# Attention/gate buffer divided into per-group tagged tiles, with a new PSUM bank plan, DMA order and step order for the three fast-product channel sets

A Trainium2 kernel in Tile, reviewed for correctness before it was run.

## The reference

~~~python
import math
import jax, jax.numpy as jnp
from jax import lax
import numpy as np
D_MODEL = 2048
BATCH = 1
SEQ = 256
DEPTH = 1
N_HEADS = 16
QK_NOPE_DIM = 128
ROPE_DIM = 64
V_HEAD_DIM = 128
Q_LORA_RANK = 512
KV_LORA_RANK = 512
MLA_WIDTH = N_HEADS * V_HEAD_DIM
CONV_WIDTH = D_MODEL
CONV_K = 3
ROPE_THETA = 10000.0
RMS_EPS = 1e-6
BLOCK_Q = 128
IN_SPLIT = [
    Q_LORA_RANK,
    KV_LORA_RANK,
    ROPE_DIM,
    MLA_WIDTH,
    CONV_WIDTH,
    CONV_WIDTH,
    CONV_WIDTH,
    CONV_WIDTH,
    D_MODEL,
    D_MODEL,
]
IN_TOTAL = sum(IN_SPLIT)
kernel_name = "hybrid_mla_shortconv_gated_merge"
def _rmsnorm(x, g):
    xf = x.astype(jnp.float32)
    r = lax.rsqrt(jnp.mean(xf * xf, axis=-1, keepdims=True) + RMS_EPS)
    return (xf * r * g.astype(jnp.float32)).astype(x.dtype)
def _rope_tables(positions):
    inv_freq = ROPE_THETA ** (-jnp.arange(0, ROPE_DIM, 2, dtype=jnp.float32) / ROPE_DIM)
    ang = positions.astype(jnp.float32)[..., None] * inv_freq
    return jnp.cos(ang), jnp.sin(ang)
def _apply_rope(x, cos, sin):
    xf = x.astype(jnp.float32)
    x1, x2 = jnp.split(xf, 2, axis=-1)
    out = jnp.concatenate([x1 * cos - x2 * sin, x1 * sin + x2 * cos], axis=-1)
    return out.astype(x.dtype)
def _causal_mla_attention(q_nope, q_rope, k_nope, k_rope, v):
    b, s, h, _ = q_nope.shape
    nb = s // BLOCK_Q
    scale = 1.0 / math.sqrt(QK_NOPE_DIM + ROPE_DIM)
    qn_blocks = q_nope.reshape(b, nb, BLOCK_Q, h, QK_NOPE_DIM).transpose(1, 0, 2, 3, 4)
    qr_blocks = q_rope.reshape(b, nb, BLOCK_Q, h, ROPE_DIM).transpose(1, 0, 2, 3, 4)
    key_pos = jnp.arange(s, dtype=jnp.int32)
    def one_block(args):
        qn, qr, blk = args
        sc = (jnp.einsum('bqhd,bkhd->bhqk', qn, k_nope)
              + jnp.einsum('bqhr,bkr->bhqk', qr, k_rope)).astype(jnp.float32) * scale
        q_pos = blk * BLOCK_Q + jnp.arange(BLOCK_Q, dtype=jnp.int32)
        mask = key_pos[None, :] <= q_pos[:, None]
        sc = jnp.where(mask[None, None], sc, -jnp.inf)
        p = jax.nn.softmax(sc, axis=-1).astype(v.dtype)
        return jnp.einsum('bhqk,bkhd->bqhd', p, v)
    out = lax.map(one_block, (qn_blocks, qr_blocks, jnp.arange(nb, dtype=jnp.int32)))
    return out.transpose(1, 0, 2, 3, 4).reshape(b, s, h, V_HEAD_DIM)
def setup_inputs(seed: int = 0) -> dict:
    key = jax.random.key(seed)
    ks = jax.random.split(key, 16)
    f32 = jnp.float32
    def w(k, shape, fan_in):
        return jax.random.normal(k, shape, f32) * (fan_in ** -0.5)
    def gain(k, n):
        return 1.0 + 0.02 * jax.random.normal(k, (n,), f32)
    x = jax.random.normal(ks[0], (BATCH, SEQ, D_MODEL), f32)
    start = jax.random.randint(ks[1], (BATCH, 1), 0, 1024, dtype=jnp.int32)
    positions = start + jnp.arange(SEQ, dtype=jnp.int32)[None, :]
    return {
        "x": x,
        "positions": positions,
        "pre_norm_g": gain(ks[2], D_MODEL),
        "w_in": w(ks[3], (D_MODEL, IN_TOTAL), D_MODEL),
        "q_a_norm_g": gain(ks[4], Q_LORA_RANK),
        "w_q_b": w(ks[5], (Q_LORA_RANK, N_HEADS * (QK_NOPE_DIM + ROPE_DIM)), Q_LORA_RANK),
        "kv_a_norm_g": gain(ks[6], KV_LORA_RANK),
        "w_kv_b": w(ks[7], (KV_LORA_RANK, N_HEADS * (QK_NOPE_DIM + V_HEAD_DIM)), KV_LORA_RANK),
        "conv_w": w(ks[8], (CONV_K, CONV_WIDTH), CONV_K),
        "w_o_mla": w(ks[9], (MLA_WIDTH, D_MODEL), MLA_WIDTH),
        "w_o_conv": w(ks[10], (CONV_WIDTH, D_MODEL), CONV_WIDTH),
        "w_out": w(ks[11], (D_MODEL, D_MODEL), D_MODEL),
        "post_norm_g": gain(ks[12], D_MODEL),
    }
def reference(x, positions, pre_norm_g, w_in, q_a_norm_g, w_q_b, kv_a_norm_g, w_kv_b,
              conv_w, w_o_mla, w_o_conv, w_out, post_norm_g):
    b, s, _ = x.shape
    cos, sin = _rope_tables(positions)
    for _layer in range(DEPTH):
        h = _rmsnorm(x, pre_norm_g)
        proj = jnp.einsum('bsd,de->bse', h, w_in)
        cuts = [int(c) for c in np.cumsum(IN_SPLIT)[:-1]]
        (q_a, c_kv, k_rope, z_mla, c_in, b_gate, c_gate, z_conv,
         g_mla, g_conv) = jnp.split(proj, cuts, axis=-1)
        q = jnp.einsum('bsr,re->bse', _rmsnorm(q_a, q_a_norm_g), w_q_b)
        q = q.reshape(b, s, N_HEADS, QK_NOPE_DIM + ROPE_DIM)
        q_nope, q_rope = q[..., :QK_NOPE_DIM], q[..., QK_NOPE_DIM:]
        kv = jnp.einsum('bsr,re->bse', _rmsnorm(c_kv, kv_a_norm_g), w_kv_b)
        kv = kv.reshape(b, s, N_HEADS, QK_NOPE_DIM + V_HEAD_DIM)
        k_nope, v = kv[..., :QK_NOPE_DIM], kv[..., QK_NOPE_DIM:]
        q_rope = _apply_rope(q_rope, cos[:, :, None, :], sin[:, :, None, :])
        k_rope = _apply_rope(k_rope, cos, sin)
        attn = _causal_mla_attention(q_nope, q_rope, k_nope, k_rope, v)
        attn = attn.reshape(b, s, MLA_WIDTH) * jax.nn.silu(z_mla)
        y_mla = jnp.einsum('bse,ed->bsd', attn, w_o_mla)
        u = c_gate * c_in
        u_pad = jnp.pad(u, ((0, 0), (CONV_K - 1, 0), (0, 0)))
        conv = sum(conv_w[k] * u_pad[:, k:k + s] for k in range(CONV_K))
        y_conv = jnp.einsum('bse,ed->bsd', b_gate * conv * jax.nn.silu(z_conv), w_o_conv)
        merged = jax.nn.sigmoid(g_mla) * y_mla + jax.nn.sigmoid(g_conv) * y_conv
        out = jnp.einsum('bsd,de->bse', merged, w_out)
        x = x + _rmsnorm(out, post_norm_g)
    return x
_drawn_inputs = setup_inputs
def setup_inputs(seed=0):
    import zlib
    import numpy as np
    out = dict(_drawn_inputs(seed))
    spreads = {}
    factors = {'q_a_norm_g': 8.0, 'kv_a_norm_g': 8.0, 'post_norm_g': 4.103}
    for name, (base, spread) in spreads.items():
        noise = np.random.default_rng([zlib.crc32(name.encode()), seed]).standard_normal(out[name].shape)
        drawn = base * np.exp(spread * noise) if base else spread * noise
        out[name] = __import__('jax').numpy.asarray(drawn.astype(out[name].dtype))
    for name, factor in factors.items():
        out[name] = (out[name] * factor).astype(out[name].dtype)
    return out
~~~

## The kernel before

This version passed the check below.

Parts that the change does not touch are left out, as marked.

~~~python
import math
from contextlib import ExitStack
import numpy as np
import concourse.bass as bass
import concourse.tile as tile
from concourse import mybir
from concourse._compat import with_exitstack
from concourse.masks import make_causal_mask, make_identity
F32 = mybir.dt.float32
F32R = mybir.dt.float32r
I32 = mybir.dt.int32
AF = mybir.ActivationFunctionType
ALU = mybir.AluOpType
PSUM = bass.MemoryType.PSUM
P = 128
S = 256
NT = S // P
D = 2048
KD = D // P
H = 16
DN = 128
DR = 64
DV = 128
R = 512
KR = R // P
HG = 2
NG = H // HG
HV = 4
NV = H // HV
EPS = 1e-6
SCALE = 1.0 / math.sqrt(DN + DR)
MASKED = -3e38
LOWEST = -3.4e38
UNIT = 2048
LINE = 32
HALF = UNIT // 2
SQ = S // 4
XW = S + R
PV = {}
# ... lines 40 to 46 left out
PV_N = _at
# ... lines 48 to 61 left out
FINE = _parts_exact(9, 7)
COARSE = _parts_exact(16, 3)
_terms = [(2.0**29 * c, 0, c) for c in FINE] + [(2.0**14 * c, 1, c) for c in FINE]
TERMS = [(w, c) for m, w, c in sorted(_terms, reverse=True) if m > 2.0**-29]
@with_exitstack
def tile_layer(ctx: ExitStack, tc: tile.TileContext, xw, w0, xb, x, pos, pvec, post_g, wc, wz, wcv, wkr, wqk, wqr, wv, cwr, wsq, out):
    nc = tc.nc
    def matmul(*a, **kw):
        return tc.keep_in_program_order(nc.tensor.matmul(*a, **kw))
    const = ctx.enter_context(tc.tile_pool(name="const", bufs=1))
    top = ctx.enter_context(tc.tile_pool(name="top", bufs=1, side="right"))
    ssq = top.tile([P, NT, LINE // 2], F32, name="ssq")
    part = top.tile([P, LINE], F32, name="part")[:, :NT]
    row_s = [top.tile([P, LINE], F32, name=f"fss{t}")[:, :1] for t in range(NT)]
    row_r = [top.tile([P, LINE], F32, name=f"frr{t}")[:, :1] for t in range(NT)]
    ident = top.tile([P, P], F32, name="ident")
    top.tile([P, 184 - P], F32, name="top_pad")
    wpool = ctx.enter_context(tc.tile_pool(name="wpool", bufs=1))
    psum = ctx.enter_context(tc.tile_pool(name="psum", bufs=1, space=PSUM))
    dram = ctx.enter_context(tc.tile_pool(name="dram", bufs=1, space=bass.MemoryType.DRAM))
    plan = []
    def add(ap, width=UNIT):
        plan.append((ap, width))
        return len(plan) - 1
    u_qa = [add(xw[i - 3] if i > 2 else None, 2 * XW) for i in range(KD // 2)]
    u_ckv = [add(wc[k]) for k in range(4)]
    u_kr = add(wkr, HALF)
    u_gate, u_head, u_grp = [[0] * 4 for _ in range(NV)], [[[] for _ in range(4)] for _ in range(H)], {}
    SETS = (1, 2, 3)
    set_unit, set_at = {}, {}
    SLOTS = (
        (("V5", "Q1"), (("q", 2),), ("V6",), ("V3", ("q", 3))),
        (("V7", "Q2"), (("p", 2),), ("V4",), (("p", 3),)),
    )
    set_raw = {"Q1": ("p", 0), "V3": ("q", 1), "Q2": ("p", 1)}
    made = {h: [] for h in range(H)}
    for h in range(H):
        g, second = divmod(h, HG)
        if g + 1 < NG:
            made[h].append(("a" if second else "r", g + 1))
    first = [("a", 0), ("r", 0), ("v", 0)]
    order = []
    for h in range(H):
        if h % HV == 0:
            order += [("z", 4 * (h // HV) + i) for i in range(3)]
            order += [("v", h // HV)] if h else []
            order += [("z", 4 * (h // HV) + 3)]
        order += (first if h == 0 else []) + [(h, 0), (h, 1), (h, 2)] + made[h] + [(h, 3)]
    for i, j in order:
# ... lines 111 to 127 left out
    PART = (0, 2, 1, 3)
# ... lines 129 to 147 left out
    def load_raw(i):
        if made_here(i):
            return
        ap, w = plan[i]
        t = early.get(i)
        if t is None:
            t = wpool.tile([P, UNIT], F32, name=f"raw{i}", tag="raw", bufs=3)
        if i == 0:
            pieces = [(S, XW, w0), (XW, 2 * XW, xb[0])]
        elif i in (1, 2):
            pieces = [(j * XW, (j + 1) * XW, xb[2 * i - 1 + j]) for j in range(2)]
        elif i in u_first:
            pieces = []
        else:
            pieces = [(0, w, ap)]
        for a, b, piece in pieces:
            d = nc.sync.dma_start(out=t[:, a:b], in_=piece)
            if i >= u_first[0]:
                tc.keep_in_program_order(d)
        raws[i] = t
        if i == u_qa[5]:
            tc.keep_in_program_order(nc.sync.dma_start(out=tables_pi, in_=pos))
        if i == u_ckv[1]:
            for t in range(NT):
                tc.keep_in_program_order(nc.sync.dma_start(out=x_tok[t], in_=x[:, t, :]))
    def split_unit(i):
        if made_here(i):
            splits[i] = split_sum(*set_unit[i])
            return
        t, w = raws.pop(i), plan[i][1]
        parts = []
        if i == u_kr:
            t = t[:, :w].rearrange("p (k c) -> p k c", k=KD)
            for h in range(2):
                both = wpool.tile([P, HALF], F32R, name=f"whi{i}_{h}", tag="whi", bufs=5)
# ... lines 183 to 188 left out
        if i <= u_qa[-1]:
            hi, lo = (wpool.tile([P, HALF], F32R, name=f"{o}{i}", tag=o, bufs=5) for o in ("whi", "wlo"))
            for j in range(2):
                k, o = 2 * i + j, j * XW
                src = x_first if k == 0 else t[:, o : o + S]
                split_scaled(x_both, src, k)
                split_act(hi[:, j * R : (j + 1) * R], lo[:, j * R : (j + 1) * R], t[:, o + S : o + XW], True)
            splits[i] = [(hi, lo)]
            return
        for h in range(0, w, HALF):
            n = min(HALF, w - h)
            if i == u_out[3, 2]:
                both = spool.tile([P, 2, HALF], F32R, name=f"whl{i}_{h}", tag=LAST[len(last_parts)], bufs=1)
                last_parts.append(both)
                hi, lo = both[:, 0, :], both[:, 1, :]
            else:
                hi = wpool.tile([P, HALF], F32R, name=f"whi{i}_{h}", tag="whi", bufs=5)
                lo = wpool.tile([P, HALF], F32R, name=f"wlo{i}_{h}", tag="wlo", bufs=5)
            split_act(hi[:, :n], lo[:, :n], t[:, h : h + n], i in (u_head[0][1][0][1], *u_first, *u_d[0][2][:2]), i in (u_grp["r", 0], u_grp["v", 0], u_head[0][0][0][1]))
            parts.append((hi, lo))
        splits[i] = parts
    def ahead(i, raw=3, split=1):
        while done["raw"] < raw_end(i, raw):
            load_raw(done["raw"])
            done["raw"] += 1
        if any(u in set_unit for u in (i, i + 1)):
            split = 2
        while done["split"] < min(i + 1 + split, done["end"]):
            while done["raw"] <= done["split"]:
                load_raw(done["raw"])
                done["raw"] += 1
            split_unit(done["split"])
            done["split"] += 1
    def take(i):
        ahead(i)
        return pieces(splits.pop(i))
    def pieces(parts):
        def piece(j, n):
            o = j * n
            h, o = o // HALF, o % HALF
            return parts[h][0][:, o : o + n], parts[h][1][:, o : o + n]
        return piece
    def bank(name, tag="mm", bufs=3):
        return psum.tile([P, 512], F32, name=name, tag=tag, bufs=bufs)
    def product(ps, a, b, first, last, **kw):
        (ah, al), (bh, bl) = a, b
        matmul(ps, ah, bh, start=first, stop=False, **kw)
        matmul(ps, ah, bl, start=False, stop=False, **kw)
        matmul(ps, al, bh, start=False, stop=last, **kw)
    def products(items, **kw):
        for ps, (ah, al), (bh, _), first, _ in items:
            matmul(ps, ah, bh, start=first, stop=False, **kw)
            matmul(ps, al, bh, start=False, stop=False, **kw)
        for ps, (ah, _), (_, bl), _, last in items:
            matmul(ps, ah, bl, start=False, stop=last, **kw)
    def first_parts(blocks):
        for ps, w, both, first, _ in blocks:
# ... lines 246 to 256 left out
    pv = const.tile([P, -(-PV_N // LINE) * LINE + S], F32, name="pv")
# ... lines 258 to 262 left out
    const.tile([P, P], F32, name="place")
    mhalf = const.tile([P, 1], F32, name="mhalf")
    nc.gpsimd.memset(mhalf[:, :], -0.5)
    hpi = const.tile([P, 1], F32, name="hpi")
    nc.gpsimd.memset(hpi[:, :], math.pi / 2)
    warm = const.tile([P, 1], F32, name="warm")
# ... lines 269 to 273 left out
    const.tile([P, LINE - 8 + 112 + P], F32, name="const_pad")
    r_x = const.tile([P, S], F32, name="r_x")
    r_both = const.tile([P, LINE], F32, name="r_both")
    nc.gpsimd.memset(r_both[:, :], 0.0)
    r_col, r_sq = r_both[:, :NT], r_both[:, NT : 2 * NT]
    main = ctx.enter_context(ExitStack())
    hp = main.enter_context(tc.tile_pool(name="hp", bufs=1, reuse_waits="tile"))
    def both_tile(n, i):
        return hp.tile([P, 4, 2 * S], F32R, name=f"{n}_both{i}", tag=f"both{i}", bufs=1)
# ... lines 283 to 288 left out
    x_both = Both("x")
    fstack = ctx.enter_context(ExitStack())
    fp = fstack.enter_context(tc.tile_pool(name="fp", bufs=1, side="right"))
    at_f = fp.tile([P, H, S], F32, name="at_f")
    cv_f = fp.tile([P, KD // 2, S], F32, name="cv_f")
    def other_half(name, shape, dt):
        return fp.tile(shape, dt, name=name, tag="other", bufs=1)
    x_half = other_half("x_half", [P, UNIT], F32)
    bstack = ctx.enter_context(ExitStack())
    bp = bstack.enter_context(tc.tile_pool(name="bp", bufs=1, side="right"))
    estack = main.enter_context(ExitStack())
    early_pool = estack.enter_context(tc.tile_pool(name="early_pool", bufs=1))
    lstack = ctx.enter_context(ExitStack())
    lp = lstack.enter_context(tc.tile_pool(name="lp", bufs=1, side="right"))
    qa = lp.tile([P, KR, 2 * S], F32R, name="qa")
    ckv = lp.tile([P, KR, 2 * S], F32R, name="ckv")
    cos_t = bp.tile([P, S], F32, name="cos_t")
    sin_t = bp.tile([P, S], F32, name="sin_t")
    kr = bp.tile([P, 2, S], F32R, name="kr")
    mask = bp.tile([P, 3 * P], F32, name="mask")
    nc.gpsimd.memset(mask[:, :], 0.0)
    for o in (0, 2 * P):
        make_causal_mask(nc, mask[:, o : o + P], mask_val=MASKED)
    lat_f = {n: at_f[:, 4 * i : 4 * i + 4, :].rearrange("p (t k) s -> p t (k s)", t=NT) for i, n in enumerate(("qa", "ckv"))}
    kr_f, kr_g = at_f[:, 8, :], at_f[:, 9, :]
    x_tok = [cv_f[:, :, :].rearrange("p k s -> p (k s)"), x_half[:, :]]
    n = 2 * XW // S
    early[u_qa[3]], early[u_qa[4]] = x_tok[0][:, : 2 * XW], x_half[:, : 2 * XW]
    early[u_qa[5]] = at_f[:, H - n :, :].rearrange("p k s -> p (k s)")
    def temp(name, shape=(P, S), dt=F32, bufs=2, tag=None):
        tag, n = tag or name.rstrip("0123456789_"), shape[-1]
        if n % LINE == 0:
            return bp.tile(list(shape), dt, name=name, tag=tag, bufs=bufs)
        return bp.tile([P, -(-n // LINE) * LINE], dt, name=name, tag=tag, bufs=bufs)[:, :n]
    def turned(src, via, n, far=None, queue=nc.gpsimd):
# ... lines 324 to 326 left out
        if far is None:
            far = dram.tile([P, P * n], F32, name="far", tag=f"far{n}", bufs=4)[:, :]
# ... lines 329 to 362 left out
    def input_norm():
# ... lines 364 to 371 left out
        far = dram.tile([NT, S // NT], F32, name="far_r")
# ... lines 373 to 392 left out
    def tables():
        pi = tables_pi
        y, n1, n2, r = (temp(f"ta_{n}", (P, SQ), bufs=1) for n in "ymnr")
        def scale(*a, **kw):
            tc.keep_in_program_order(nc.gpsimd.tensor_scalar(*a, **kw))
        def minus(*a):
# ... lines 399 to 456 left out
    def latent_norm(name, pss, then=None):
# ... lines 458 to 466 left out
        far = dram.tile([P, NT * R], F32, name=f"far_{name}")
# ... lines 468 to 474 left out
    def latent_split(name, both, g):
        f = lat_f[name].rearrange("p t (i k x) -> p k t i x", i=4, k=KR)
        for k in range(KR):
            hi, lo = (both[:, k, o : o + S].rearrange("p (t i x) -> p t i x", t=NT, i=4) for o in (0, S))
# ... lines 479 to 482 left out
    table_parts = tables()
    ps_q = [bank(f"qa{t}") for t in range(NT)]
    for i in range(KD // 2):
        ahead(u_qa[i], raw=3 + len(early), split=0)
        if i == 0:
            next(table_parts)
        w = take(u_qa[i])
        for j in range(2):
            latent_products(ps_q, 2 * i + j, w, j)
    ps_c = [bank(f"ckv{t}", **({"tag": "x", "bufs": 1} if t else {})) for t in range(NT)]
    for i in range(4):
        w = take(u_ckv[i])
        for k4 in range(4):
            latent_products(ps_c, 4 * i + k4, w, k4)
        if i == 1:
            r_come = input_norm()
            qa_come = latent_norm("qa", ps_q, r_come)
        if i == 3:
            next(table_parts)
            qa_come()
    ahead(u_kr)
    w = splits.pop(u_kr)
    ps = bank("kr")
    for k in range(KD):
        matmul(ps[:, :], w[k // 8][:, k % 8], x_both[:, k, :], start=k == 0, stop=k == KD - 1)
    ckv_come = latent_norm("ckv", ps_c)
    tc.keep_in_program_order(nc.scalar.activation(warm[:, :], mhalf[:, :], AF.Sigmoid))
    next(table_parts)
# ... lines 511 to 514 left out
    def key_rope():
        rows(kr_f)
        rope(kr_f, kr_f, True)
        split_act(kr[:, 0, :], kr[:, 1, :], kr_f)
    def pair(name, shape, bufs=1):
        return [temp(f"{name}_{n}", shape, F32R, bufs, tag=f"{name}_{n}") for n in ("hi", "lo")]
    groups = {}
    def narrow(names, w, j, src, kws=({}, {})):
        pss = [bank(n, **kw) for n, kw in zip(names, kws)]
        blocks = [
            (ps, w((j + i) * KR + k, P), src[:, k, :], k == 0, k == KR - 1)
            for i, ps in enumerate(pss) for k in range(KR)
        ]
        first_parts(blocks)
        def rest():
            second_parts(blocks)
            for ps in pss:
                f = temp("f")
                whole(f[:, :], ps)
                yield f
        return rest
    def group_a(g, together=False):
        w = take(u_grp["a", g])
        q = narrow([f"qn{g}_{j}" for j in range(HG)], w, 0, qa)
        keys = lambda: narrow([f"kn{g}_{j}" for j in range(HG)], w, HG, ckv, ({}, {"tag": "st", "bufs": 1}))
        k = keys() if together else None
        yield
        qn, kn = pair("qn", (P, HG, S)), temp("kn", (P, 2, HG, S), F32R, 1)
        fs = q()
        if g == 0:
            fs = list(fs)
            ahead(u_grp["v", 0])
        for j, f in enumerate(fs):
            split_act(qn[0][:, j, :], qn[1][:, j, :], f[:, :])
        for j, f in enumerate((k or keys())()):
            split_act(kn[:, 0, j, :], kn[:, 1, j, :], f[:, :])
        groups["a", g] = qn, kn
    def group_r(g):
        kw = {} if g else {"tag": "cv", "bufs": 2}
        rest = narrow([f"qr{g}"], take(u_grp["r", g]), 0, qa, (kw,))
        yield
        qr = temp("qr", (P, HG, S), F32R)
        (f,) = rest()
        rope(f[:, :], f[:, :])
        for j in range(HG):
            own, other = (slice(DR * i, DR * i + DR) for i in (j, 1 - j))
            split_act(qr[own, j, :], qr[other, j, :], f[own, :], g == 0)
        groups["r", g] = qr
    def group_v(v):
        vv = pair("vv", (P, NT, HV * DV))
        w = take(u_grp["v", v])
        for t in range(NT):
            ps = bank(f"vv{v}_{t}", **({"tag": "cv", "bufs": 2} if v else {}))
            for k in range(KR):
                c = [ckv[:, k, o + t * P : o + (t + 1) * P] for o in (0, S)]
                product(ps[:, :], c, w(k, HV * DV), k == 0, k == KR - 1)
            split_act(vv[0][:, t, :], vv[1][:, t, :], ps[:, :], v == 0)
        groups["v", v] = vv
# ... lines 573 to 579 left out
    def scores(h):
        (qn, kn), qr = groups["a", h // HG], groups["r", h // HG]
        j = h % HG
        sc, wide_sc = bank(f"sc{h}", tag="st", bufs=1), bank(f"sw{h}")
        t0, t1 = slice(0, P), slice(P, S)
        mm = matmul
        o = sc[:, :S].rearrange("p (i k) -> p i k", i=2)
        mm(o, qn[0][:, j, t0], kn[:, :, j, :P], start=True, stop=False)
        mm(sc[:, :P], qn[1][:, j, t0], kn[:, 0, j, :P], start=False, stop=False)
        mm(o, qr[:, j, t0], kr[:, :, :P], start=False, stop=True)
        o = wide_sc[:, :].rearrange("p (i k) -> p i k", i=2)
        mm(o, qn[0][:, j, t1], kn[:, :, j, :], start=True, stop=False)
        mm(wide_sc[:, :S], qn[1][:, j, t1], kn[:, 0, j, :], start=False, stop=False)
        mm(o, qr[:, j, t1], kr[:, :, :], start=False, stop=True)
        return lambda behind: softmax(h, sc, wide_sc, behind)
    def softmax(h, sc, wide_sc, behind):
        if h == 0:
            temp("pad", (P, 4 * LINE), bufs=1)
# ... lines 598 to 631 left out
    def values(h, pt):
        vv = groups["v", h // HV]
        j = h % HV
        o = bank(f"o{h}", tag="o", bufs=1)
        vs = slice(j * DV, (j + 1) * DV)
        both = o[:, :].rearrange("p (i q) -> p i q", i=2)
        mm = matmul
        mm(both, vv[0][:, 0, vs], pt[:, :, :S], start=True, stop=False)
        yield
        mm(o[:, :S], vv[1][:, 0, vs], pt[:, 0, :S], start=False, stop=False)
        mm(o[:, P:S], vv[1][:, 1, vs], pt[:, 0, S:], start=False, stop=False)
        mm(both[:, :, P:], vv[0][:, 1, vs], pt[:, :, S:], start=False, stop=True)
        at = at_t[:, h // HV, :, :].rearrange("p t (i k x) -> p t i k x", i=4, k=HV)[:, :, :, j, :]
        f = temp("f")
        whole(f[:, :], o)
        nc.vector.tensor_tensor(at, f[:, :].rearrange("p (t i x) -> p t i x", t=NT, i=4), at, op=ALU.mult)
    at_t = at_f[:, :, :].rearrange("p (v t k) s -> p v t (k s)", v=NV, t=NT)
    far_cv, far_m = (
        [dram.tile([P, NT * 512], F32, name=f"far_{n}{g}") for g in range(4)] for n in ("cv", "m")
    )
    z_ps = {}
    def quarter(pss, w, i, first=(0, 0), ts=range(NT), **kw):
        for t in ts:
            for k4 in range(4):
                k = 4 * i + k4
                a = [x_both[:, k, o + t * P : o + (t + 1) * P] for o in (0, S)]
                product(pss[t][:, :], a, w(k4, 512), first[t] is not None and k == 4 * first[t], k == KD - 1, **(kw if first[t] is None else {}))
    def gates(v, i):
        if i == 0:
            z_ps["now"] = [bank(f"z{v}_{t}") for t in range(NT)]
        quarter(z_ps["now"], take(u_gate[v][i]), i)
    def gates_done(v):
        for t in range(NT):
            ps, g, r = z_ps["now"][t], at_t[:, v, t, :], r_col[:, t : t + 1]
            now = nc.scalar.activation(g, ps[:, :], AF.Silu, scale=r)
            if v == 0:
                tc.keep_in_program_order(now)
    def gates_turn(v, t):
        g = at_t[:, v, t, :]
        go, come = turned(g, temp("cw", (P, 512), bufs=2), 4)
        go()
        return lambda: come(g)
# ... lines 674 to 677 left out
    def channels(h, i):
        if h // 4 in SETS and h % 4 < 2:
            for what, u in u_head[h][i]:
                set_step(h // 4, what, take(u))
            return
        if i == 0:
            cv_ps["now"] = [bank(f"cv{h}_{t}", tag="cv", bufs=2) for t in range(NT)]
        quarter(cv_ps["now"], take(u_head[h][i][0][1]), i)
        if h == H - 2 and i in (0, 2):
            u = u_first[i // 2]
            tc.keep_in_program_order(nc.sync.dma_start(out=early[u][:, :], in_=plan[u][0]))
        if i == 3:
            if h == H - 1:
                ahead(u_first[0])
                split_branch(2)
            channels_done(*divmod(h, 4))
    set_ps, set_res, set_part = {}, {}, {}
    room = early_pool.tile([P, 3 * HALF], F32, name="room")
    set_t = room[:, :UNIT]
    at_slot = at_f[:, :, :].rearrange("p (v k) s -> p v (k s)", v=NV)
    def set_s(j):
        return [room[:, UNIT:], at_slot[:, 3 if j < 3 else 0, :]]
    def set_load(j):
        tc.keep_in_program_order(nc.sync.dma_start(out=set_t, in_=wcv[4 * j + 1, 0]))
        for i, part in enumerate(set_s(j)):
            tc.keep_in_program_order(nc.sync.dma_start(out=part, in_=wcv[4 * j, 0][:, i * HALF : (i + 1) * HALF]))
    def set_add(dst, src):
        tc.keep_in_program_order(nc.gpsimd.dma_start(out=dst, in_=src, accum_op=ALU.add))
    def set_add_t(j):
        set_add(set_t, wcv[4 * j, 0])
    def set_add_s(j, i):
        set_add(set_s(j)[i], wcv[4 * j, 1][:, i * HALF : (i + 1) * HALF])
    def set_form(n, i):
        if "now" not in set_part:
            set_part["now"] = other_half("set_forms", [P, 2, 4, 2, P], F32R)
        nc.sync.dma_start(
            out=set_part["now"][:, i].rearrange("p k j c -> p (k j c)").bitcast(F32), in_=far_form[n][:, : 8 * P]
        )
    def split_sum(j, name):
        if name == "V6":
            while done["raw"] <= set_at[j, "V3"]:
                load_raw(done["raw"])
                done["raw"] += 1
            nc.vector.tensor_tensor(set_t, set_t, raws[set_at[j, "V3"]][:, :], op=ALU.add)
        halves = set_s(j) if name == "V7" else [set_t[:, :HALF], set_t[:, HALF:]]
        parts = []
        for h, half in enumerate(halves):
            hi = wpool.tile([P, HALF], F32R, name=f"chi{j}_{name}_{h}", tag="whi", bufs=5)
            lo = wpool.tile([P, HALF], F32R, name=f"clo{j}_{name}_{h}", tag="wlo", bufs=5)
            split_act(hi[:, :], lo[:, :], half)
            parts.append((hi, lo))
        return parts
    SET_BANK = {"X": ("x", 1), "Y": ("cv", 2), "Z": ("cv", 2), "W": ("cv", 2)}
    def set_bank(j, b):
        if (j, b) not in set_ps:
            tag, bufs = SET_BANK[b]
            set_ps[j, b] = bank(f"set{j}_{b}", tag=tag, bufs=bufs)
        return set_ps[j, b]
    def set_product(j, f, b, w):
        first = (j, b) not in set_ps
        ps = set_bank(j, b)
        for k in range(4):
            if f in ("5", "3", "6", "7"):
                a = [set_part["now"][:, f in ("6", "7"), k, i, :] for i in range(2)]
            else:
                i, t = {"11": (0, 0), "12": (1, 0), "22": (1, 1)}[f]
                a = [x_both[:, 4 * i + k, o + t * P : o + (t + 1) * P] for o in (0, S)]
# ... lines 745 to 750 left out
    def set_step(j, what, w):
        if what == "Q1":
            set_product(j, "11", "X", w)
            set_copy(j, "a", "X", temp("cg", (P, 512), bufs=1)[:, :])
        elif what == "V5":
            set_product(j, "5", "Z", w)
            set_copy(j, "c", "Z", cv_t(j, 1))
            set_form("3", 0)
        elif what == "V6":
            set_product(j, "6", "X", w)
            set_copy(j, "b", "X", cv_t(j, 0))
            set_form("7", 1)
            set_add(set_t, wcv[4 * j + 1, 1])
        elif what == "V3":
            set_product(j, "3", "Z", w)
        elif what == "V7":
# ... lines 767 to 842 left out
    cv_w = bp.tile([P, NT, 512], F32, name="cv_w")
    KH = KD // 2
    FORMS = ("11", "5", "6", "7", "22", "3", "12")
    far_form = {n: dram.tile([P, KH * 2 * P], F32, name=f"far_form{n}") for n in FORMS}
# ... lines 847 to 886 left out
    def bring_form(n):
        tc.keep_in_program_order(
            nc.sync.dma_start(
                out=form[n][:, :, :, :].rearrange("p k j c -> p (k j c)").bitcast(F32), in_=far_form[n][:, :]
            )
        )
# ... lines 893 to 896 left out
    def score(h, later=False):
        made_here = scores(h)
        def rest():
            ps_by_head[h], come = made_here(later)
            coming.append(come)
        return rest if later else rest()
    def form_step(h, i):
        if h < H - 2:
            for _ in range((3, 2, 2)[i] if h < 3 else 1):
                next(form_steps)
        j = h // 4 + 1
        if h % 4 == 3 and j in SETS:
            if i == 0:
                set_load(j)
            elif i == 1:
                set_add_t(j)
            else:
                set_form("5", 0)
                set_form("6", 1)
    far_at = dram.tile([P, HALF], F32, name="far_at")
    m_raw = []
    def turned_unit(far, both, first, tag=None, queue=nc.sync):
        box = []
        def load():
            name = f"turned_{both.name}{first}"
            if tag:
                t = spool.tile([P, UNIT], F32, name=name, tag=tag, bufs=1)
            else:
                t = wpool.tile([P, UNIT], F32, name=name, tag="raw", bufs=3)
            for i, f in enumerate(far):
                tc.keep_in_program_order(queue.dma_start(out=t[:, i * 1024 : (i + 1) * 1024], in_=f[:, :]))
            box.append(t)
# ... lines 929 to 936 left out
        return [[load if i == 0 else None, split(i), None, None] for i in range(len(far))]
    def split_turned(src, both, t, keep=False):
        ts, lo = slice(t * P, (t + 1) * P), slice(t * P + S, (t + 1) * P + S)
        split_act(quarters(both[:, :, ts]), quarters(both[:, :, lo]), by_rows(src, 4), keep)
    class Late(list):
        def __init__(self, name, make):
            list.__init__(self, [None] * 4)
            self.name, self.make = name, make
        def __getitem__(self, i):
            if list.__getitem__(self, i) is None:
                self[i] = self.make(i)
            return list.__getitem__(self, i)
    at_b, cv_b = (Late(n, lambda i, n=n: both_tile(n, i)) for n in ("at", "cv"))
    def split_branch(i):
        for t in range(NT):
            split_turned(at_t[:, i, t, :], at_b[i], t, True)
    cv_u = [u for a, b in ((0, 2), (2, 4)) for u in turned_unit(far_cv[a:b], cv_b, a)]
    for h in range(H):
        v, at = divmod(h, HV)
        if h == H - 2:
            estack.close()
            lstack.close()
            mstack = ctx.enter_context(ExitStack())
            fleft = main.enter_context(tc.tile_pool(name="fleft", bufs=1, reuse_waits="tile"))
            form["11"] = fleft.tile([P, KH, 2, P], F32R, name="form_11", tag="f11", bufs=1)
            for u in range(2):
                early[u_first[u]] = sums["rt", u] = fleft.tile([P, UNIT], F32, name=f"first_rt{u}", tag=f"rt{u}", bufs=1)
            mvp = mstack.enter_context(tc.tile_pool(name="mvp", bufs=1))
            tap = taps(3, (1, 0), [[mvp.tile([P, 512], F32, name=f"mv_{d}") for d in (1, 2)], None])
            next(tap)
        if at == 0:
            for i in range(4):
                gates(v, i)
# ... lines 970 to 985 left out
                elif v and i == 3:
                    next(tap)
                if v in SETS and i in (1, 3):
                    set_add_s(v, i // 2)
            if not v:
                latent_split("ckv", ckv, "kv_g")
            gates_done(v)
            if v:
                arrive()
        if h == 0:
            ahead(u_grp["r", 0])
            for i in first:
                finish_all(make(*i))
        if at == 2:
            score(h)
        if h == 6 and 3 in SETS:
            tc.keep_in_program_order(nc.sync.dma_start(out=far_at[:, :], in_=at_slot[:, 0, :]))
        if h == H - 2 and 3 in SETS:
            tc.keep_in_program_order(nc.sync.dma_start(out=at_slot[:, 0, :], in_=far_at[:, :]))
        channels(h, 0)
        form_step(h, 0)
        if v and at == 0 or h == H - 1:
            next(tap)
        if h == 0:
            score(h)
        if at in (1, 3) and h < H - 1:
            arrive()
        if at == 0:
            coming.append(gates_turn(v, 0))
        channels(h, 1)
        if at == 0:
            arrive()
            coming.append(gates_turn(v, 1))
# ... lines 1019 to 1077 left out
    wides = right.enter_context(tc.tile_pool(name="wides", bufs=1, side="right", reuse_waits="tile"))
    spool = right.enter_context(tc.tile_pool(name="spool", bufs=1, side="right", reuse_waits="tile"))
    LAST = ("f5", "f6")
    last_parts = []
    def form_tile(pool, n):
        return pool.tile([P, KH, 2, P], F32R, name=f"form_{n}", tag=f"f{n}", bufs=1)
    def sum_tile(name, tag, u):
        pool = fleft if tag == "rt" else spool
        return pool.tile([P, UNIT], F32, name=name, tag=f"{tag}{u}", bufs=1)
# ... lines 1087 to 1096 left out
    def wide(name, tag, bufs=1):
        return wides.tile([P, 512], F32, name=name, tag=tag, bufs=bufs)
    kept = {}
    def keep(key, t):
        kept[key] = dram.tile([P, 512], F32, name="kept_" + "_".join(map(str, key)))
        tc.keep_in_program_order(nc.sync.dma_start(out=kept[key][:, :], in_=t[:, :]))
    def again(key, t):
        tc.keep_in_program_order(nc.gpsimd.dma_start(out=t[:, :], in_=kept[key][:, :]))
    seq, pending, now = [], {}, [0]
    def later(n, fn):
        pending.setdefault(now[0] + n, []).append(fn)
    def unit(load=None, split=None, mm=None, after=None):
        seq.append([load, split, mm, after])
    blocks_begun = [0]
    def plain_banks(name):
        odd = blocks_begun[0] % 2
        blocks_begun[0] += 1
        return [bank(f"{name}_{t}", **({"tag": "x", "bufs": 1} if odd and t else {})) for t in range(NT)]
    def plain(i, pss, both, kk, after=None):
        def load():
            if done["raw"] <= i:
                load_raw(i)
                done["raw"] += 1
        def split():
# ... lines 1121 to 1123 left out
            return pieces(splits.pop(i))
        def mm(w):
            if kk == 0:
                pss.extend(plain_banks(f"sq{i}"))
# ... lines 1128 to 1176 left out
    def paired(i, n, c, combine):
# ... lines 1178 to 1186 left out
        def split(name, u, src, plus, then):
            def go():
# ... lines 1189 to 1195 left out
                for h in range(2):
                    hi = wpool.tile([P, HALF], F32R, name=f"shi{i}_{name}{u}_{h}", tag="whi", bufs=5)
                    lo = wpool.tile([P, HALF], F32R, name=f"slo{i}_{name}{u}_{h}", tag="wlo", bufs=5)
# ... lines 1199 to 1203 left out
            return go
        def mm(b, f, u, first, last):
            tag, bufs = {"X": ("st", 1), "Z": ("cv", 2), "Y": ("o", 1)}[b]
            def go(w):
# ... lines 1208 to 1269 left out
    ORDER = ("Q1", "V5", "V6", "V7", "V3", "V4", "Q2")
# ... lines 1271 to 1278 left out
    M_TAGS = ("f7", "f3", "f22", "f12")
    m_b = Late("m", lambda i: spool.tile([P, 4, 2 * S], F32R, name=f"m_both{i}", tag=M_TAGS[i], bufs=1))
# ... lines 1281 to 1302 left out
    def last_fetches():
        area = spool.tile([P, UNIT], F32, name="m3_area", tag="f6", bufs=1)
# ... lines 1305 to 1318 left out
    AHEAD = 8
# ... lines 1320 to 1364 left out
    last_m = m_load[2][0]
    def out_products(pss, w, kk, ts=range(NT), first=False, last=False, **kw):
        products([
            (
# ... lines 1369 to 1373 left out
    set_t = spool.tile([P, UNIT], F32, name="set_t", tag="rb0", bufs=1)
# ... lines 1375 to 1379 left out
    def split_set(name, src):
        parts = []
        for h in range(2):
            hi = wpool.tile([P, HALF], F32R, name=f"ohi_{name}_{h}", tag="whi", bufs=5)
            lo = wpool.tile([P, HALF], F32R, name=f"olo_{name}_{h}", tag="wlo", bufs=5)
# ... lines 1385 to 1400 left out
    def form_split(n, src):
        if n in ("5", "7"):
            set_forms["57"] = set_forms.get("57") or spool.tile([P, 2, 4, 2, P], F32R, name="m_form57", tag="rc1", bufs=1)
            f = set_forms["57"][:, "57".index(n)]
        else:
            set_forms["63"] = set_forms.get("63") or spool.tile([P, 2, 4, 2, P], F32R, name="m_form63", tag="rb1", bufs=1)
# ... lines 1407 to 1415 left out
    def make_63():
# ... lines 1417 to 1420 left out
        form_split("3", a12)
    def set_form(f, k):
        if f in set_forms:
            return set_forms[f][:, k, 0, :], set_forms[f][:, k, 1, :]
        i, t = {"11": (0, 0), "12": (1, 0), "22": (1, 1)}[f]
        return [m_b[i][:, k, o + t * P : o + (t + 1) * P] for o in (0, S)]
    BANKS = {"X": ("st", 1), "Y": ("o", 1), "Z": ("cv", 2), "W": ("cv", 2)}
# ... lines 1428 to 1442 left out
    def out_block(c, t, ps):
        cs = slice(512 * c, 512 * c + 512)
        junk = op.tile([P, 512], F32, name=f"junk{c}_{t}", tag="junk", bufs=2)
# ... lines 1446 to 1469 left out
    def finish_by_two(t, ps):
# ... lines 1471 to 1475 left out
        dg = op.tile([P, P], F32, name="dg")
        tc.keep_in_program_order(nc.scalar.activation(dg[:, :], ident[:, :], AF.Copy, scale=rr[:, 0:1]))
        o = op.tile([P, 512], F32, name="o_fin")
# ... lines 1479 to 1495 left out
    def col_step(kk, after=None):
        def mm(w):
            set_bank("W")
            out_products([set_ps["Z"], set_ps["W"]], w, kk, (1,), first=kk == 2, last=kk == 3)
# ... lines 1500 to 1519 left out
    def last_pass(t, b, after):
        def go():
            if not last:
                last.extend(split_plan(u_out[3, kk]) for kk in (2, 3))
            return last
        def mm(ws):
            for kk, w in zip((2, 3), ws):
                out_products([set_ps[b]] * NT, w, kk, (t,), last=kk == 3, skip_group_check=True)
# ... lines 1528 to 1567 left out
    for j, (_, mm, after) in enumerate(steps):
# ... lines 1569 to 1572 left out
        if j == 4:
            main.close()
            op = ctx.enter_context(tc.tile_pool(name="op", bufs=1))
            xr = op.tile([P, NT, D], F32, name="xr")
            og = op.tile([P, NT, D], F32, name="og")
            gb = op.tile([P, D], F32, name="gb")
            set_7 = op.tile([P, UNIT], F32, name="set_7")
# ... lines 1580 to 1591 left out
def kernel(x, positions, pre_norm_g, w_in, q_a_norm_g, w_q_b, kv_a_norm_g, w_kv_b,
# ... lines 1593 to 1614 left out
    cols = {
        "pre_g": _feat(arr(pre_norm_g)), "q_g": _feat(arr(q_a_norm_g)), "kv_g": _feat(arr(kv_a_norm_g)),
        "freq": np.tile(freq, 4)[:, None],
# ... lines 1618 to 1648 left out
    for name, a in arrays.items():
        ins[f"{name}_dram"] = a
        args.append(
            nc.dram_tensor(f"{name}_dram", a.shape, mybir.dt.from_np(a.dtype), kind="ExternalInput").ap()
        )
    args.append(nc.dram_tensor("out_dram", (S, D), F32, kind="ExternalOutput").ap())
# ... lines 1655 to 1659 left out
~~~

## The change

The change splits the single attention/gate buffer into four separately tagged tiles. Groups that are idle can then lend their space to the set sums and to form "3", and groups 0 and 1 are parked in DRAM and brought back at the end. One "mm" bank becomes a "y" bank. The set steps are reordered, forms "3" and "6" are kept over sets where possible, and the weight loads from the first gate on are issued in program order.

~~~diff
--- before.py
+++ after.py
@@ -89,9 +89,9 @@
     u_gate, u_head, u_grp = [[0] * 4 for _ in range(NV)], [[[] for _ in range(4)] for _ in range(H)], {}
     SETS = (1, 2, 3)
     set_unit, set_at = {}, {}
     SLOTS = (
-        (("V5", "Q1"), (("q", 2),), ("V6",), ("V3", ("q", 3))),
+        (("V5", ("q", 2)), ("Q1", "V3"), ("V6",), (("q", 3),)),
         (("V7", "Q2"), (("p", 2),), ("V4",), (("p", 3),)),
     )
     set_raw = {"Q1": ("p", 0), "V3": ("q", 1), "Q2": ("p", 1)}
     made = {h: [] for h in range(H)}
@@ -161,9 +161,9 @@
         else:
             pieces = [(0, w, ap)]
         for a, b, piece in pieces:
             d = nc.sync.dma_start(out=t[:, a:b], in_=piece)
-            if i >= u_first[0]:
+            if i >= u_gate[0][0]:
                 tc.keep_in_program_order(d)
         raws[i] = t
         if i == u_qa[5]:
             tc.keep_in_program_order(nc.sync.dma_start(out=tables_pi, in_=pos))
@@ -206,8 +206,10 @@
                 lo = wpool.tile([P, HALF], F32R, name=f"wlo{i}_{h}", tag="wlo", bufs=5)
             split_act(hi[:, :n], lo[:, :n], t[:, h : h + n], i in (u_head[0][1][0][1], *u_first, *u_d[0][2][:2]), i in (u_grp["r", 0], u_grp["v", 0], u_head[0][0][0][1]))
             parts.append((hi, lo))
         splits[i] = parts
+        if i in set_unit and set_unit[i][1] == "V3":
+            sum_raw(t)
     def ahead(i, raw=3, split=1):
         while done["raw"] < raw_end(i, raw):
             load_raw(done["raw"])
             done["raw"] += 1
@@ -227,9 +229,9 @@
             o = j * n
             h, o = o // HALF, o % HALF
             return parts[h][0][:, o : o + n], parts[h][1][:, o : o + n]
         return piece
-    def bank(name, tag="mm", bufs=3):
+    def bank(name, tag="mm", bufs=2):
         return psum.tile([P, 512], F32, name=name, tag=tag, bufs=bufs)
     def product(ps, a, b, first, last, **kw):
         (ah, al), (bh, bl) = a, b
         matmul(ps, ah, bh, start=first, stop=False, **kw)
@@ -288,9 +290,13 @@
             return self.tiles[k // 4][p, k % 4, s]
     x_both = Both("x")
     fstack = ctx.enter_context(ExitStack())
     fp = fstack.enter_context(tc.tile_pool(name="fp", bufs=1, side="right"))
-    at_f = fp.tile([P, H, S], F32, name="at_f")
+    def at_tile(name, v, shape=(P, HALF), dt=F32):
+        return fp.tile(list(shape), dt, name=name, tag=f"at{v}", bufs=1)
+    at_now = [at_tile(f"at_{v}", v) for v in range(NV)]
+    def at_t(v):
+        return at_now[v][:, :].rearrange("p (t c) -> p t c", t=NT)
     cv_f = fp.tile([P, KD // 2, S], F32, name="cv_f")
     def other_half(name, shape, dt):
         return fp.tile(shape, dt, name=name, tag="other", bufs=1)
     x_half = other_half("x_half", [P, UNIT], F32)
@@ -308,14 +314,14 @@
     mask = bp.tile([P, 3 * P], F32, name="mask")
     nc.gpsimd.memset(mask[:, :], 0.0)
     for o in (0, 2 * P):
         make_causal_mask(nc, mask[:, o : o + P], mask_val=MASKED)
-    lat_f = {n: at_f[:, 4 * i : 4 * i + 4, :].rearrange("p (t k) s -> p t (k s)", t=NT) for i, n in enumerate(("qa", "ckv"))}
-    kr_f, kr_g = at_f[:, 8, :], at_f[:, 9, :]
+    lat_f = {n: at_t(i) for i, n in enumerate(("qa", "ckv"))}
+    kr_f, kr_g = at_now[2][:, :S], at_now[2][:, S : 2 * S]
     x_tok = [cv_f[:, :, :].rearrange("p k s -> p (k s)"), x_half[:, :]]
-    n = 2 * XW // S
+    room = early_pool.tile([P, 3 * HALF], F32, name="room")
     early[u_qa[3]], early[u_qa[4]] = x_tok[0][:, : 2 * XW], x_half[:, : 2 * XW]
-    early[u_qa[5]] = at_f[:, H - n :, :].rearrange("p k s -> p (k s)")
+    early[u_qa[5]] = room[:, : 2 * XW]
     def temp(name, shape=(P, S), dt=F32, bufs=2, tag=None):
         tag, n = tag or name.rstrip("0123456789_"), shape[-1]
         if n % LINE == 0:
             return bp.tile(list(shape), dt, name=name, tag=tag, bufs=bufs)
@@ -488,9 +494,9 @@
             next(table_parts)
         w = take(u_qa[i])
         for j in range(2):
             latent_products(ps_q, 2 * i + j, w, j)
-    ps_c = [bank(f"ckv{t}", **({"tag": "x", "bufs": 1} if t else {})) for t in range(NT)]
+    ps_c = [bank(f"ckv{t}", tag="xy"[t], bufs=1) for t in range(NT)]
     for i in range(4):
         w = take(u_ckv[i])
         for k4 in range(4):
             latent_products(ps_c, 4 * i + k4, w, k4)
@@ -534,10 +540,14 @@
                 yield f
         return rest
     def group_a(g, together=False):
         w = take(u_grp["a", g])
-        q = narrow([f"qn{g}_{j}" for j in range(HG)], w, 0, qa)
-        keys = lambda: narrow([f"kn{g}_{j}" for j in range(HG)], w, HG, ckv, ({}, {"tag": "st", "bufs": 1}))
+        cv2 = {"tag": "cv", "bufs": 2}
+        h = HG * g - 1
+        q = narrow([f"qn{g}_{j}" for j in range(HG)], w, 0, qa, ({}, {}) if g else (cv2, cv2))
+        in_set = h // 4 in SETS and h % 4 < 2
+        kws = (cv2, cv2) if in_set else ({"tag": "y", "bufs": 1}, {"tag": "st", "bufs": 1})
+        keys = lambda: narrow([f"kn{g}_{j}" for j in range(HG)], w, HG, ckv, kws)
         k = keys() if together else None
         yield
         qn, kn = pair("qn", (P, HG, S)), temp("kn", (P, 2, HG, S), F32R, 1)
         fs = q()
@@ -549,10 +559,9 @@
         for j, f in enumerate((k or keys())()):
             split_act(kn[:, 0, j, :], kn[:, 1, j, :], f[:, :])
         groups["a", g] = qn, kn
     def group_r(g):
-        kw = {} if g else {"tag": "cv", "bufs": 2}
-        rest = narrow([f"qr{g}"], take(u_grp["r", g]), 0, qa, (kw,))
+        rest = narrow([f"qr{g}"], take(u_grp["r", g]), 0, qa)
         yield
         qr = temp("qr", (P, HG, S), F32R)
         (f,) = rest()
         rope(f[:, :], f[:, :])
@@ -579,9 +588,10 @@
                 pass
     def scores(h):
         (qn, kn), qr = groups["a", h // HG], groups["r", h // HG]
         j = h % HG
-        sc, wide_sc = bank(f"sc{h}", tag="st", bufs=1), bank(f"sw{h}")
+        sc = bank(f"sc{h}", tag="st", bufs=1)
+        wide_sc = bank(f"sw{h}", **({"tag": "y", "bufs": 1} if h and h % HV == 0 else {}))
         t0, t1 = slice(0, P), slice(P, S)
         mm = matmul
         o = sc[:, :S].rearrange("p (i k) -> p i k", i=2)
         mm(o, qn[0][:, j, t0], kn[:, :, j, :P], start=True, stop=False)
@@ -640,13 +650,12 @@
         yield
         mm(o[:, :S], vv[1][:, 0, vs], pt[:, 0, :S], start=False, stop=False)
         mm(o[:, P:S], vv[1][:, 1, vs], pt[:, 0, S:], start=False, stop=False)
         mm(both[:, :, P:], vv[0][:, 1, vs], pt[:, :, S:], start=False, stop=True)
-        at = at_t[:, h // HV, :, :].rearrange("p t (i k x) -> p t i k x", i=4, k=HV)[:, :, :, j, :]
+        at = at_t(h // HV).rearrange("p t (i k x) -> p t i k x", i=4, k=HV)[:, :, :, j, :]
         f = temp("f")
         whole(f[:, :], o)
         nc.vector.tensor_tensor(at, f[:, :].rearrange("p (t i x) -> p t i x", t=NT, i=4), at, op=ALU.mult)
-    at_t = at_f[:, :, :].rearrange("p (v t k) s -> p v t (k s)", v=NV, t=NT)
     far_cv, far_m = (
         [dram.tile([P, NT * 512], F32, name=f"far_{n}{g}") for g in range(4)] for n in ("cv", "m")
     )
     z_ps = {}
@@ -661,14 +670,14 @@
             z_ps["now"] = [bank(f"z{v}_{t}") for t in range(NT)]
         quarter(z_ps["now"], take(u_gate[v][i]), i)
     def gates_done(v):
         for t in range(NT):
-            ps, g, r = z_ps["now"][t], at_t[:, v, t, :], r_col[:, t : t + 1]
+            ps, g, r = z_ps["now"][t], at_t(v)[:, t, :], r_col[:, t : t + 1]
             now = nc.scalar.activation(g, ps[:, :], AF.Silu, scale=r)
             if v == 0:
                 tc.keep_in_program_order(now)
     def gates_turn(v, t):
-        g = at_t[:, v, t, :]
+        g = at_t(v)[:, t, :]
         go, come = turned(g, temp("cw", (P, 512), bufs=2), 4)
         go()
         return lambda: come(g)
     cv_slots = cv_f[:, :, :].rearrange("p (j t k) s -> p j t (k s)", j=2, t=NT)
@@ -691,13 +700,14 @@
                 ahead(u_first[0])
                 split_branch(2)
             channels_done(*divmod(h, 4))
     set_ps, set_res, set_part = {}, {}, {}
-    room = early_pool.tile([P, 3 * HALF], F32, name="room")
     set_t = room[:, :UNIT]
-    at_slot = at_f[:, :, :].rearrange("p (v k) s -> p v (k s)", v=NV)
+    spare = {}
     def set_s(j):
-        return [room[:, UNIT:], at_slot[:, 3 if j < 3 else 0, :]]
+        if j not in spare:
+            spare[j] = at_tile(f"set_s{j}", (2, 0, 1)[j - 1])
+        return [room[:, UNIT:], spare[j][:, :]]
     def set_load(j):
         tc.keep_in_program_order(nc.sync.dma_start(out=set_t, in_=wcv[4 * j + 1, 0]))
         for i, part in enumerate(set_s(j)):
             tc.keep_in_program_order(nc.sync.dma_start(out=part, in_=wcv[4 * j, 0][:, i * HALF : (i + 1) * HALF]))
@@ -706,29 +716,36 @@
     def set_add_t(j):
         set_add(set_t, wcv[4 * j, 0])
     def set_add_s(j, i):
         set_add(set_s(j)[i], wcv[4 * j, 1][:, i * HALF : (i + 1) * HALF])
-    def set_form(n, i):
+    def form_slot(n):
+        if n == "3":
+            return set_part["3"][:, :, :, :]
         if "now" not in set_part:
             set_part["now"] = other_half("set_forms", [P, 2, 4, 2, P], F32R)
-        nc.sync.dma_start(
-            out=set_part["now"][:, i].rearrange("p k j c -> p (k j c)").bitcast(F32), in_=far_form[n][:, : 8 * P]
+        return set_part["now"][:, n == "6"]
+    def set_form(n, at=None):
+        if at is not None:
+            set_part["3"] = at_tile(f"form3_{at}", at, (P, 4, 2, P), F32R)
+        tc.keep_in_program_order(
+            nc.sync.dma_start(
+                out=form_slot(n).rearrange("p k j c -> p (k j c)").bitcast(F32), in_=far_form[n][:, : 8 * P]
+            )
         )
     def split_sum(j, name):
-        if name == "V6":
-            while done["raw"] <= set_at[j, "V3"]:
-                load_raw(done["raw"])
-                done["raw"] += 1
-            nc.vector.tensor_tensor(set_t, set_t, raws[set_at[j, "V3"]][:, :], op=ALU.add)
         halves = set_s(j) if name == "V7" else [set_t[:, :HALF], set_t[:, HALF:]]
         parts = []
         for h, half in enumerate(halves):
             hi = wpool.tile([P, HALF], F32R, name=f"chi{j}_{name}_{h}", tag="whi", bufs=5)
             lo = wpool.tile([P, HALF], F32R, name=f"clo{j}_{name}_{h}", tag="wlo", bufs=5)
             split_act(hi[:, :], lo[:, :], half)
             parts.append((hi, lo))
+        if name == "V6":
+            set_add(set_t, wcv[4 * j + 1, 1])
         return parts
-    SET_BANK = {"X": ("x", 1), "Y": ("cv", 2), "Z": ("cv", 2), "W": ("cv", 2)}
+    def sum_raw(t):
+        nc.vector.tensor_tensor(set_t, set_t, t[:, :], op=ALU.add)
+    SET_BANK = {"X": ("x", 1), "Y": ("y", 1), "Z": ("cv", 2), "W": ("cv", 2)}
     def set_bank(j, b):
         if (j, b) not in set_ps:
             tag, bufs = SET_BANK[b]
             set_ps[j, b] = bank(f"set{j}_{b}", tag=tag, bufs=bufs)
@@ -737,9 +754,9 @@
         first = (j, b) not in set_ps
         ps = set_bank(j, b)
         for k in range(4):
             if f in ("5", "3", "6", "7"):
-                a = [set_part["now"][:, f in ("6", "7"), k, i, :] for i in range(2)]
+                a = [form_slot(f)[:, k, i, :] for i in range(2)]
             else:
                 i, t = {"11": (0, 0), "12": (1, 0), "22": (1, 1)}[f]
                 a = [x_both[:, 4 * i + k, o + t * P : o + (t + 1) * P] for o in (0, S)]
             product(ps[:, :], a, w(k, 512), first and k == 0, k == 3, **({} if first else {"skip_group_check": True}))
@@ -754,14 +771,12 @@
             set_copy(j, "a", "X", temp("cg", (P, 512), bufs=1)[:, :])
         elif what == "V5":
             set_product(j, "5", "Z", w)
             set_copy(j, "c", "Z", cv_t(j, 1))
-            set_form("3", 0)
+            set_form("7")
         elif what == "V6":
             set_product(j, "6", "X", w)
             set_copy(j, "b", "X", cv_t(j, 0))
-            set_form("7", 1)
-            set_add(set_t, wcv[4 * j + 1, 1])
         elif what == "V3":
             set_product(j, "3", "Z", w)
         elif what == "V7":
             set_product(j, "7", "X", w)
@@ -900,9 +915,9 @@
             ps_by_head[h], come = made_here(later)
             coming.append(come)
         return rest if later else rest()
     def form_step(h, i):
-        if h < H - 2:
+        if h < 4 or h % 4 > 1 and h < H - 2:
             for _ in range((3, 2, 2)[i] if h < 3 else 1):
                 next(form_steps)
         j = h // 4 + 1
         if h % 4 == 3 and j in SETS:
@@ -910,11 +925,14 @@
                 set_load(j)
             elif i == 1:
                 set_add_t(j)
             else:
-                set_form("5", 0)
-                set_form("6", 1)
-    far_at = dram.tile([P, HALF], F32, name="far_at")
+                set_form("5")
+                if j == SETS[0]:
+                    set_form("6")
+                if j != 2:
+                    set_form("3", 3 if j == 1 else 0)
+    far_at = {v: dram.tile([P, HALF], F32, name=f"far_at{v}") for v in (0, 1)}
     m_raw = []
     def turned_unit(far, both, first, tag=None, queue=nc.sync):
         box = []
         def load():
@@ -948,9 +966,9 @@
             return list.__getitem__(self, i)
     at_b, cv_b = (Late(n, lambda i, n=n: both_tile(n, i)) for n in ("at", "cv"))
     def split_branch(i):
         for t in range(NT):
-            split_turned(at_t[:, i, t, :], at_b[i], t, True)
+            split_turned(at_t(i)[:, t, :], at_b[i], t, True)
     cv_u = [u for a, b in ((0, 2), (2, 4)) for u in turned_unit(far_cv[a:b], cv_b, a)]
     for h in range(H):
         v, at = divmod(h, HV)
         if h == H - 2:
@@ -997,12 +1015,14 @@
             for i in first:
                 finish_all(make(*i))
         if at == 2:
             score(h)
-        if h == 6 and 3 in SETS:
-            tc.keep_in_program_order(nc.sync.dma_start(out=far_at[:, :], in_=at_slot[:, 0, :]))
-        if h == H - 2 and 3 in SETS:
-            tc.keep_in_program_order(nc.sync.dma_start(out=at_slot[:, 0, :], in_=far_at[:, :]))
+        if h in (6, 10):
+            tc.keep_in_program_order(nc.sync.dma_start(out=far_at[h // 4 - 1][:, :], in_=at_now[h // 4 - 1][:, :]))
+        if h == H - 2:
+            for i in range(2):
+                at_now[i] = at_tile(f"at_back{i}", i)
+                tc.keep_in_program_order(nc.sync.dma_start(out=at_now[i][:, :], in_=far_at[i][:, :]))
         channels(h, 0)
         form_step(h, 0)
         if v and at == 0 or h == H - 1:
             next(tap)
@@ -1110,9 +1130,9 @@
     blocks_begun = [0]
     def plain_banks(name):
         odd = blocks_begun[0] % 2
         blocks_begun[0] += 1
-        return [bank(f"{name}_{t}", **({"tag": "x", "bufs": 1} if odd and t else {})) for t in range(NT)]
+        return [bank(f"{name}_{t}", **({"tag": "xy"[t], "bufs": 1} if odd else {})) for t in range(NT)]
     def plain(i, pss, both, kk, after=None):
         def load():
             if done["raw"] <= i:
                 load_raw(i)
~~~

## The check

The check is the build for the chip, then a run in the instruction-level simulator with its race detector on. The run must end, and the outputs must be finite and agree with the reference within bounds. The ways it can end:

A. it passes
B. a data race: two accesses to the same memory (SBUF, PSUM or DRAM) that nothing orders, a PSUM bank conflict among them
C. a semaphore race: a wait that different increments can meet, or an increment or clear that is not ordered with a wait and can change what the wait sees
D. deadlock or hang: instructions wait on each other for ever, whether the build finds the cycle, the simulator stops, or the run times out
E. NaN or inf turns up in an output or on the way
F. wrong values: finite, but they differ from the reference by more than the check allows
G. a read of memory that was never written or still holds another tile's data, or an access out of bounds
H. the build refuses the kernel: no space, an operand or instruction that the hardware rules do not allow, or a check of the builder such as low-precision accumulation
I. the chip stops the program with an error

## The review, before the run

**Highest risk: the four `at` slots.** Each tag `at0`..`at3` has `bufs=1`. A tile takes its slot at its first write and gives it back only after its last accessor. The tenants, in order of first write, are as follows.

- **at0.** `at_0` holds the `qa` latent and then gate group 0, and its last accessor is the `far_at[0]` store at h=6. `set_s2` is written at h=7 and last used by V7 at h=9. `form3_0` is loaded at h=11 and used by V3 at h=12. `at_back0` is written at h=14. Each tenant ends before the next begins, because `at_now[0]` is rebound.
- **at1.** `at_1` is stored at h=10, `set_s3` runs from h=11 to 13, and `at_back1` comes at h=14. This is safe.
- **at3.** `at_3` is created early, but its old early user, `early[u_qa[5]]`, now sits in `room`. Its first write is therefore `gates_done(3)` at h=12. `form3_3` runs from h=3 to V3 of set 2 at h=8. This is safe.
- **at2.** `at_2` is first written early, through `kr_f, kr_g = at_now[2][:, :S], at_now[2][:, S : 2 * S]`, since head 0's scores need `kr`. `set_s(1)` then allocates `at_tile(f"set_s{j}", (2, 0, 1)[j - 1])`, which is tag `at2`. Its first write is `set_load(1)` at h=3.
 - `at_now[2]` is never rebound. The only rebinding is `for i in range(2): at_now[i] = at_tile(f"at_back{i}", i)`.
 - `gates_done(2)` at h=8, `values` for heads 8 to 11 and `split_branch(2)` at h=15 all go through `at_t(2)` to the original `at_2`.

So `at_2` holds its only slot from the key-rope stage to h=15, while `set_s1` wants that slot at h=3.

The wait closes into a cycle. `set_s1`'s DMA waits for the release of `at_2`. That release waits for `gates_done(2)`, which needs the z products of group 2. Matmuls are kept in program order, so those products come after set 1's V7 product, whose weights are split from `set_s1`. The sync queue gives a second path: `set_load` is kept in program order, and the change now also keeps every weight load with `i >= u_gate[0][0]` in order, so group 2's weights queue behind the blocked DMA. The old code had no such cycle, because `at_slot` was a view of one live tile.

**PSUM.** mm 2 + x 1 + y 1 + st 1 + cv 2 + o 1 = 8 banks, which is all of them. During the gates both "mm" banks are held, and `wide_sc` moves to "y" when `h and h % HV == 0`. Group v>0 uses "cv". Keys use "cv" at h=5, 9, 13, after the set's last product into "cv". `ps_c` uses "x" and "y". No cycle was found here.

**Set arithmetic.** V5 is split from `set_t`. Splitting V3 then runs `sum_raw` to form V6, and splitting V6 triggers the accumulate for V4. The new SLOTS order keeps that sequence, and Tile orders the in-place updates against the splits.

**Forms.** "5" then "7" use half 0 of `set_part["now"]`. "6" stays in half 1 for all three sets. "3" for set 2 reuses the copy in `at3`. Each overwrite follows its last reader.

**`room`.** It is 3072 wide and the early unit needs 1536. It is last used at h=13, and `estack` closes at h=14.

**Form steps.** The number of `next(form_steps)` calls falls from 54 to 36. Whether later code drains the generator is not visible, so some doubt remains: a form that was never written would be read as NaN from DRAM.

**Numerics.** The product groupings and the start/stop flags are unchanged.

**Least trusted place:** `at_now[2]`, with `set_s1` sharing tag `at2`.

A 6%, B 2%, C 1%, D 80%, E 2%, F 2%, G 4%, H 3%, I 0%

Forecast: D

## The result

The version deadlocked.

~~~text
DeadlockException: Deadlock detected!
Tile set_s1_1850 (needed by I-1852, InstDMACopy from kernel.py::713) is waiting for a slot of tag 'at2' of pool 'fp' (bufs=1); all of that tag's slots are held by at_2_111.
If the tiles on a line above must be live at the same time, raise bufs= for their tag or give some of them another tag.
  line 1675, in kernel: with tile.TileContext(nc, schedule_with_timeline_sim=True) as tc:
~~~

## The repair

A later version passed the same check. Against the failing version:

~~~diff
--- before.py
+++ after.py
@@ -287,19 +287,19 @@
             self.tiles = [both_tile(n, i) for i in range(4)]
         def __getitem__(self, key):
             p, k, s = key
             return self.tiles[k // 4][p, k % 4, s]
     x_both = Both("x")
     fstack = ctx.enter_context(ExitStack())
     fp = fstack.enter_context(tc.tile_pool(name="fp", bufs=1, side="right"))
     def at_tile(name, v, shape=(P, HALF), dt=F32):
         return fp.tile(list(shape), dt, name=name, tag=f"at{v}", bufs=1)
-    at_now = [at_tile(f"at_{v}", v) for v in range(NV)]
+    at_now = [at_tile(f"at_{v}", v) for v in range(3)] + [None]
     def at_t(v):
         return at_now[v][:, :].rearrange("p (t c) -> p t c", t=NT)
     cv_f = fp.tile([P, KD // 2, S], F32, name="cv_f")
     def other_half(name, shape, dt):
         return fp.tile(shape, dt, name=name, tag="other", bufs=1)
     x_half = other_half("x_half", [P, UNIT], F32)
     bstack = ctx.enter_context(ExitStack())
     bp = bstack.enter_context(tc.tile_pool(name="bp", bufs=1, side="right"))
     estack = main.enter_context(ExitStack())
@@ -664,18 +664,20 @@
             for k4 in range(4):
                 k = 4 * i + k4
                 a = [x_both[:, k, o + t * P : o + (t + 1) * P] for o in (0, S)]
                 product(pss[t][:, :], a, w(k4, 512), first[t] is not None and k == 4 * first[t], k == KD - 1, **(kw if first[t] is None else {}))
     def gates(v, i):
         if i == 0:
             z_ps["now"] = [bank(f"z{v}_{t}") for t in range(NT)]
         quarter(z_ps["now"], take(u_gate[v][i]), i)
     def gates_done(v):
+        if v > 1:
+            at_now[v] = at_tile(f"at_new{v}", v)
         for t in range(NT):
             ps, g, r = z_ps["now"][t], at_t(v)[:, t, :], r_col[:, t : t + 1]
             now = nc.scalar.activation(g, ps[:, :], AF.Silu, scale=r)
             if v == 0:
                 tc.keep_in_program_order(now)
     def gates_turn(v, t):
         g = at_t(v)[:, t, :]
         go, come = turned(g, temp("cw", (P, 512), bufs=2), 4)
         go()
~~~

## Which parts matter

Each of these was run through the same check:

- only the part of the repair at lines 673 to 673 (from `for t in range(NT):`) of the failing version: passed the check

## Why

The fault is one tile object serving two separate lives. `at_now = [at_tile(f"at_{v}", v) for v in range(NV)]` makes `at_2`, the only tile of its name, on tag `at2` with `bufs=1`.

Its first life is key-rope scratch, through `kr_f, kr_g = at_now[2][:, :S], at_now[2][:, S : 2 * S]`. Its second is gate group 2, through `at_t(2)`. Between the two, the change lends the same tag to set 1: `spare[j] = at_tile(f"set_s{j}", (2, 0, 1)[j - 1])` gives `at2` for j = 1.

In code order:

1. `at_2` has been written by the time `key_rope` ends, and so holds the only slot. This precedes the scores of head 0, which read `kr`.
2. At h = 3, `form_step(3, 0)` has j = 3 // 4 + 1 = 1 and calls `set_load(1)`. It issues three DMAs, into `set_t`, `room[:, UNIT:]` and `set_s1`; the third is the first write of `set_s1`. Counting from the diff headers, line 713 is that DMA, `nc.sync.dma_start(out=part, ...)`. This is the waiter.
3. By h = 5, V7 of set 1 has been split from `set_s(j)`.
4. At h = 8, `gates(2, i)` forms the z products and `gates_done(2)` writes `at_2` again. The values of heads 8 to 11 follow, and `split_branch(2)` comes at h = 15.

The holder `at_2` comes first, and its last accessors lie after the waiter. The slot is released only after those accessors.

`gates_done(2)` needs the z products, which come behind set 1's V7 products because `matmul` keeps program order. V7's weights are read from `set_s1`, which is waiting. That is a cycle, and the message names its two ends: `set_s1_1850` waits for `at2`, held by `at_2_111`.

The repair adds two lines in `gates_done`: `if v > 1:` and `at_now[v] = at_tile(f"at_new{v}", v)`. Group 2 then has its own tile, first written at h = 8, after the last use of `set_s1`, which comes by h = 5. The last use of `at_2` in the lines shown is key rope, so its slot is free by h = 3. This cures the fault, because the two lives really are separate and nothing written in the first is read in the second.

The run of that part alone passed, so it decides. The other hunk, `for v in range(3)] + [None]`, is not needed. With the rebinding in place, the early `at_3` is simply never written in the lines shown and takes no slot. For v = 3 the rebinding changes little, since `at_3` was already first written at `gates_done(3)`.

The message gives only the waiter and the holder, so it does not show which edge closed the cycle. The new in-order weight loads, `if i >= u_gate[0][0]:`, queue group 2's weights behind the blocked DMA and give a second path. Whether the build would still fail without that line was not run. Limiting the rebinding to v = 2 was also not run.

## On a chip

The check uses no chip, and the failing version did not reach the simulator either, because the deadlock was found while the kernel was built. In the lines shown the bytes do not conflict: the key-rope scratch is finished before `set_s1` is written, and group 2 is written only after V7 has been split. The harm is therefore in the tile lifetimes alone; this rests on the tool message, the code and the passing run, not on any chip run.

## The review in hindsight

The review was right, and it named the same waiter, holder and tag as the tool. The deciding step was listing every tenant of each one-slot tag in order of first write, and then asking whether `at_now[2]` was ever rebound. It quoted `for i in range(2): at_now[i] = at_tile(f"at_back{i}", i)` and saw that only groups 0 and 1 get a new tile.

It also separated `at_3`, which is not written until h = 12, from `at_2`, which key rope writes early. That explains why `at2` deadlocks while `at3` can be lent to `form3_3`.

It left the lower count of `next(form_steps)` calls as an open doubt, because the lines that would settle it are not printed. The passing run keeps that count, so it does no harm. No real flaw affects the forecast.

## What to carry to other kernels

When a large buffer is cut into tagged tiles so that idle parts can be lent out, list the tenants of each tag in order of first write, with the last accessor of each. A tile object used before and after the loan keeps its slot through the gap, even if its contents are dead there. With `bufs=1`, and where nothing written in the first life is read in the second, allocate a new tile object at the start of the second life, as the passing run does; contents that are still needed must be saved elsewhere and brought back, as groups 0 and 1 are. A write through an early scratch view such as `kr_f` counts as a write of the tile object, so the tile takes its slot there.
